# A change to a kernel

A Trainium2 kernel in Tile for eight cores. Each change is traced through the code before it is run; then its result is given, and at the end why.

## The inputs

From the reference program:

~~~python
D_MODEL = 1024
BATCH = 1
SEQ = 512
DEPTH = 2
CTX_LEN = 256
GRID_W = 64
RMS_EPS = 1e-6
D_FF = 4 * D_MODEL
RW_HEADS = 8
RW_HEAD_DIM = 64
RW_WIDTH = RW_HEADS * RW_HEAD_DIM
RW_DECAY_RANK = 64
RW_ICLR_RANK = 64
RW_GATE_RANK = 128
RW_VRES_RANK = 32
RW_GN_EPS = 64e-5
RW_SPLIT = (RW_WIDTH, 2 * RW_WIDTH, 3 * RW_WIDTH,
            3 * RW_WIDTH + RW_DECAY_RANK,
            3 * RW_WIDTH + 2 * RW_DECAY_RANK,
            3 * RW_WIDTH + 2 * RW_DECAY_RANK + RW_ICLR_RANK,
            3 * RW_WIDTH + 2 * RW_DECAY_RANK + 2 * RW_ICLR_RANK)
RW_COLS = 3 * RW_WIDTH + 2 * RW_DECAY_RANK + 2 * RW_ICLR_RANK + RW_GATE_RANK
GLA_HEADS = 4
GLA_DK = 64
GLA_DV = 128
GLA_KW = GLA_HEADS * GLA_DK
GLA_VW = GLA_HEADS * GLA_DV
GLA_QKV_W = 2 * GLA_KW + GLA_VW
GLA_GATE_RANK = 16
GLA_TAU = 16.0
GLA_CHUNK = 64
GLA_SPLIT = (GLA_QKV_W, GLA_QKV_W + GLA_GATE_RANK, GLA_QKV_W + 2 * GLA_GATE_RANK)
GLA_COLS = GLA_QKV_W + 2 * GLA_GATE_RANK + GLA_VW
~~~

The reference program's inputs, by name, type and shape, before any split over the cores:

~~~text
x: bfloat16 [1, 512, 1024]
c: bfloat16 [1, 1024]
ctx: bfloat16 [1, 256, 1024]
c_ctx: bfloat16 [1024]
w_in: bfloat16 [2, 1024, 5536]
rw_mu: bfloat16 [2, 1920]
rw_w0: bfloat16 [2, 2, 512]
rw_w_up: bfloat16 [2, 2, 64, 512]
rw_a0: bfloat16 [2, 2, 512]
rw_a_up: bfloat16 [2, 2, 64, 512]
rw_g_up: bfloat16 [2, 128, 512]
rw_k_k: bfloat16 [2, 512]
rw_k_a: bfloat16 [2, 512]
rw_r_k: bfloat16 [2, 8, 64]
rw_gn_w: bfloat16 [2, 512]
rw_gn_b: bfloat16 [2, 512]
rw_vres_down: bfloat16 [1, 512, 32]
rw_vres_up: bfloat16 [1, 32, 512]
rw_vres_bias: bfloat16 [1, 512]
rw_out: bfloat16 [2, 512, 1024]
gla_conv: bfloat16 [2, 3, 1024]
gla_alpha_up: bfloat16 [2, 2, 16, 256]
gla_alpha_bias: bfloat16 [2, 2, 256]
gla_norm_w: bfloat16 [2, 128]
gla_out: bfloat16 [2, 512, 1024]
merge_out: bfloat16 [2, 1024, 1024]
mlp_w1: bfloat16 [2, 1024, 4096]
mlp_w2: bfloat16 [2, 4096, 1024]
ada_w: bfloat16 [2, 1024, 6144]
ada_b: bfloat16 [2, 6144]
norm_mix_pre: bfloat16 [2, 1024]
norm_mix_post: bfloat16 [2, 1024]
norm_ffn_pre: bfloat16 [2, 1024]
norm_ffn_post: bfloat16 [2, 1024]
~~~

## The kernel

This version passes the check below. Parts that the changes do not touch are left out, as marked.

~~~python
import math
import concourse.bass as bass
import concourse.tile as tile
from concourse import mybir
BF = mybir.dt.bfloat16
F32 = mybir.dt.float32
AF = mybir.ActivationFunctionType
OP = mybir.AluOpType
GROUPS = [list(range(8))]
EIGHT = ("core_a", "core_b", "hbm")
DBG = None
def input_shard_spec():
# ... lines 13 to 38 left out
HALF = (slice(0, 64), slice(64, 128))
LAT = slice(0, 512)
CTX = slice(512, 768)
# ... lines 42 to 44 left out
        self.kern, self.engine, self.ins = kern, engine, ins
# ... lines 46 to 53 left out
class Kern:
    def __init__(self, tc, ins, outs):
        self.tc, self.nc, self.ins, self.out = tc, tc.nc, ins, outs[0]
# ... lines 57 to 66 left out
    def p2(self):
        return self.pp.tile([128, 1024], F32, name="p2", tag="p2", bufs=2)
    def p1(self):
        return self.pp.tile([128, 512], F32, name="p1", tag="p1", bufs=4)
    def mm(self, out, lhsT, rhs, start=True, stop=True):
        return self.nc.tensor.matmul(out, lhsT, rhs, start=start, stop=stop)
    def warm(self, n, behind=None):
        ps = self.p1()
# ... lines 75 to 78 left out
    def act(self, out, in_, func=AF.Copy, **kw):
        i = self.nc.scalar.activation(out, in_, func, **kw)
        if func in (AF.Tanh, AF.Ln):
            assert (func == AF.Tanh) == (self.tset == 0)
            self.after(i, self.tload, False)
            self.tops.append(i)
        return i
    def after(self, a, b, sync=True):
        c = mybir.DependencyClass.Sync if sync else mybir.DependencyClass.NoSync
        self.tc.add_manual_dep(a.ins, b.ins.name, mybir.DependencyInfo(c, mybir.DependencyReason.DATA), reason="order")
    tsets = ("exp_and_others", "natural_log_exp_and_others")
    def table(self, t, behind=()):
        i = self.nc.scalar.preload_act_table_set(self.tsets[t])
        for p in list(self.tops) + list(behind):
            self.after(i, p, False)
        self.tset, self.tload, self.tops = t, i, []
# ... lines 95 to 99 left out
    def allgather(self, dst, src, pat):
        with self.tc.collective(replica_groups=GROUPS, shared_outs=[dst], sems=1) as cc:
            n = cc.remote_dma_broadcast_einops(dst, src, remote_sem=cc.sems[0], repeat=pat)
            cc.wait_inc(cc.sems[0], n, acquire=[dst])
# ... lines 104 to 110 left out
        self.act(out, in_, AF.Ln, scale=scale, bias=b)
        self.tops.append(self.act(out, out, AF.Exp, scale=-0.5))
# ... lines 113 to 115 left out
    def consts(self):
# ... lines 117 to 123 left out
        self.idb = cp.tile([128, 128], BF, name="idb")
# ... lines 125 to 131 left out
    def consts_late(self):
# ... lines 133 to 148 left out
        selk = cp.tile([128, 2, 64], BF, name="selk")
# ... lines 150 to 152 left out
        self.selr, self.selk = selr, selk
        self.selgq = cp.tile([128, 2, 64], BF, name="selgq")
        self.selgk = cp.tile([128, 2, 64], BF, name="selgk")
# ... lines 156 to 173 left out
        self.fb = []
# ... lines 175 to 189 left out
        self.incg = cp.tile([128, 64], BF, name="incg")
        self.after(nc.vector.tensor_scalar(out=self.incg[:], in0=inc[:], scalar1=1.0 / 16, scalar2=None, op0=OP.mult), self.scins, False)
# ... lines 192 to 207 left out
        dv = nc.vector
        mDT = cp.tile([128, 64], BF, name="mDT")
        mMG = cp.tile([128, 128], BF, name="mMG")
        self.after(dv.scalar_tensor_tensor(out=mDT[:], in0=stx[:], scalar=-1.0, in1=m16[:], op0=OP.mult, op1=OP.mult), self.scins, False)
        self.after(dv.tensor_copy(out=mMG[:, 0:64], in_=stx[:]), self.scins, False)
        self.after(dv.tensor_copy(out=mMG[:, 64:128], in_=inc[:]), self.scins, False)
# ... lines 214 to 216 left out
        self.after(dv.tensor_tensor(out=mD[:], in0=stt[:], in1=m16[:], op=OP.mult), self.scins, False)
        self.after(dv.tensor_tensor(out=mL2[:], in0=stt[:], in1=m32[:], op=OP.mult), self.scins, False)
        self.after(dv.tensor_tensor(out=mL1[:], in0=mL2[:], in1=mD[:], op=OP.subtract), self.scins, False)
        self.after(dv.tensor_tensor(out=mL2[:], in0=stt[:], in1=mL2[:], op=OP.subtract), self.scins, False)
        self.mDT, self.mMG, self.mD, self.mL1, self.mL2 = mDT, mMG, mD, mL1, mL2
    def vecs_a(self):
        nc, ins = self.nc, self.ins
# ... lines 224 to 235 left out
    def silu_c(self):
        nc = self.nc
        ps = self.pp.tile([128, 2048], BF, name="pt", tag="p2", bufs=2)
# ... lines 239 to 241 left out
        th = self.cp.tile([128, 2, 8], F32, name="cth")
# ... lines 243 to 254 left out
        nc, ins, pid = self.nc, self.ins, self.pid
# ... lines 256 to 287 left out
    def layer_consts(self, l, behind=None):
# ... lines 289 to 302 left out
        pv = self.sp.tile([128, 8], F32, name="pv", tag="pv", bufs=2)
# ... lines 304 to 306 left out
        self.pv = pv
# ... lines 308 to 315 left out
        nc, ins, pid = self.nc, self.ins, self.pid
# ... lines 317 to 338 left out
        t2 = self.wp.tile([128, 8, 320], BF, name="wgate")
        for c0, n, col in ((256, 64, pid * 64 + 2976), (0, 256, pid * 256 + 3488)):
# ... lines 341 to 343 left out
        self.wgate = t2
    def load_small(self, l):
        nc, ins = self.nc, self.ins
        up = self.wp.tile([128, 128], BF, name="wup")
        us = self.wp.tile([128, 4, 64], BF, name="wus")
# ... lines 349 to 358 left out
        gu = self.wp.tile([128, 64], BF, name="wgu")
        nc.sync.dma_start(out=gu[:], in_=ins["rw_g_up"][l, :, :])
        self.gu = gu
        if l == 1:
            vd = self.wp.tile([128, 32], BF, name="wvd")
# ... lines 364 to 368 left out
    def load_tail(self, l, gate):
        nc, ins = self.nc, self.ins
# ... lines 371 to 374 left out
        wo = self.wp.tile([128, 8, 1024], BF, name="wo")
# ... lines 376 to 381 left out
        self.wo, self.wm, self.w1, self.w2 = wo, wm, w1, w2
# ... lines 383 to 389 left out
    def ada(self, l, behind=None):
        nc, aw = self.nc, self.aw
        mine = self.cp.tile([128, 6, 2], F32, name="mod_mine", tag="mod_mine%d" % l)
        ps = self.p1()
# ... lines 394 to 401 left out
        every = self.cp.tile([128, 8, 12], F32, name="mod_all", tag="mod_all%d" % l)
        self.allgather(every[:], mine[:].rearrange("p j a -> p (j a)"), "R p f -> S p R f")
        self.every = every
# ... lines 405 to 420 left out
    def rstd(self, src, n, scale=1.0):
# ... lines 422 to 424 left out
        ps = self.p1()
# ... lines 426 to 446 left out
    def residual(self, l, x, m, n, gain, scale=1.0):
# ... lines 448 to 458 left out
    def lowrank(self, h):
        ps = self.p1()
        p3 = ps[:].rearrange("p (j f) -> p j f", j=4)
        for j, c0 in enumerate((128, 256, 384, 768)):
# ... lines 463 to 469 left out
    def gather(self, h, n):
        ev = self.bp.tile([128, 2, 8, 4, 96], BF, name="every", tag="every", bufs=2)
        o = [ev[:, q] if n == 96 else ev[:, q, :, :, 0:n] for q in range(2)]
        with self.tc.collective(replica_groups=GROUPS, shared_outs=o, sems=2) as cc:
            w = [cc.remote_dma_broadcast_einops(o[q], h[:, 4 * q:4 * q + 4, 0:n], remote_sem=cc.sems[q], repeat="R p k f -> S p R k f") for q in range(2)]
# ... lines 475 to 479 left out
    def proj(self, ev, w, c0, m, k_tiles=8, ctx=True):
        ps = self.p2()
# ... lines 482 to 493 left out
    def projmix(self, ev, c0, m, cols, fb, big=False):
        w = self.wproj
        if big:
            pl = self.p2()
            pc = pl[:, 512:1024]
        else:
            pl, pc = self.p1(), self.p1()
# ... lines 501 to 504 left out
        for rows, col in cols:
            i = self.nc.vector.tensor_copy(out=self.seqv(fb[rows, LO:LO + 512]), in_=self.perm(pl[rows, 0:512], col))
            self.act(fb[rows, CO:CO + 256], pc[rows, 0:256])
        return i
    def mix(self, i, fb):
        ps = self.p2()
        for s, o in ((LAT, LO), (CTX, CO - 512)):
            for n, j in enumerate((1, 0, 2)):
                d = self.dg[:, i, 0 if (j == 2 and i < 4) else j, :]
                self.mm(ps[:, s], d, fb[:, s.start + o + j - 1:s.stop + o + j - 1], start=n == 0, stop=n == 2)
        return ps
# ... lines 516 to 519 left out
        return self.sp.tile(shape, dt, name=name, tag="i%d" % i)
    def mm768(self, ps, lhsT, rhs, m=128, po=0):
        for s in (LAT, CTX):
            self.mm(ps[po:po + m, s], lhsT, rhs[:, s])
    def quad(self, n, fn, chunks=range(12)):
        for c in chunks:
            for h in HALF:
                o, a, b = fn(h, c)
                self.mm(o, a, b)
    def logits(self, f, up, bias):
        ps = self.p2()
        for s in (LAT, CTX):
            w = (s.stop - s.start) // 64
            for h in HALF:
                self.mm(ps[h, s].rearrange("p (c n) -> p c n", n=64), self.e0[h, :],
                        self.us[h, bias, :].unsqueeze(1).broadcast_to([64, w, 64]), True, False)
            for c in range(s.start // 64, s.stop // 64):
                for h in HALF:
                    self.mm(ps[h, 64 * c:64 * c + 64], f[h, 64 * c:64 * c + 64], self.us[h, up, :], False, 64 * c + 64 == s.stop)
        return ps
    def cums(self, lw, mask):
        ps = self.p2()
        self.quad(64, lambda h, c: (ps[h, 64 * c:64 * c + 64], lw[h, c, :], mask[h, :]))
        return ps
    def lastv(self, ps, name):
        lam = self.sp.tile([128, 12], F32, name=name)
        v = self.c3(ps[:, 0:768])
        self.act(lam[0:64, 0:4].unsqueeze(2), v[0:64, 8:12, 63:64], AF.Exp)
        self.act(lam[0:64, 4:12].unsqueeze(2), v[0:64, 0:8, 63:64], AF.Exp)
        self.act(lam[64:128, :].unsqueeze(2), v[64:128, ::-1, 0:1], AF.Exp)
        return lam
    FW = [8, 9, 10, 11, 0, 1, 2, 3, 4, 5, 6, 7]
    BW = [11, 10, 9, 8, 7, 6, 5, 4, 3, 2, 1, 0]
    def c3(self, ap):
        return ap.rearrange("p (c t) -> p c t", t=64)
    def layer(self, l, x, hown, ev, stage):
        nc, sp = self.nc, self.sp
        dv, po = nc.vector, nc.gpsimd
        rcol, gcol = (l == 1), (l == 0)
        full = slice(0, 128)
        A0, A1 = HALF
        n = 96 if l == 0 else 64
        pv = self.pv
        fb = self.fb
        def t768(name, tag=None, dt=BF):
            return sp.tile([128, 768], dt, name=name, tag=tag or name)
        def t12(name, tag=None, dt=BF):
            return sp.tile([128, 12, 64], dt, name=name, tag=tag or name)
        vv, f_wd, f_ad, f_rk = t768("vv"), t768("f_wd"), t768("f_ad"), t768("f_rk")
        f_gd, f_gqk, ald = t768("f_gd"), t768("f_gqk"), t768("ald")
        def silu(out, ps, rows):
            th = t768("th", dt=F32)
            self.act(th[rows, :], ps[rows, 0:768], AF.Tanh, scale=0.5)
            dv.scalar_tensor_tensor(out=out[rows, :], in0=th[rows, :], scalar=1.0, in1=ps[rows, 0:768], op0=OP.add, op1=OP.mult)
        def flip(dst, src, neg=False):
            ps = self.p2()
            self.quad(64, lambda h, c: (ps[h, 64 * c:64 * c + 64], src(h, c), self.idb[h, h]))
            self.act(dst, self.c3(ps[:, 0:768]), AF.Copy, scale=-1.0 if neg else 1.0)
# ... lines 578 to 581 left out
                e.tensor_copy(out=o.rearrange("p (w r) -> p w r", r=8), in_=lat.rearrange("p r w -> p w r"))
            else:
                e.tensor_copy(out=o.rearrange("p (r w) -> p r w", w=64), in_=lat)
            e.tensor_copy(out=dst[:, co:co + 256].rearrange("p (r w) -> p r w", w=32), in_=stage[:, :, j, 64:96])
        def cat(t):
            return t[:].rearrange("p d c -> p (d c)")
        def sel(w, src):
            ps = self.p2()
            self.mm768(ps, w, src)
            return ps
        QR = sp.tile([128, 12, 2, 64], BF, name="QR")
        Kb, Bb = t12("Kb", "qs"), t12("Bb")
        kr, rd, rkp, kq, kk = t768("kr"), t768("rd"), t768("rkp"), t768("kq"), t768("kk")
# ... lines 595 to 602 stand in the diff
            return dv.tensor_copy(out=self.seqv(fb[i][rows, LO:LO + 512]), in_=self.perm(ps[rows, 0:512], col))
        def ctx_ev(i, ps):
            self.act(fb[i][:, CO:CO + 256], ps[:, 0:256])
        with self.tc.manual_schedule(engines={mybir.EngineType.PE, mybir.EngineType.Activation, mybir.EngineType.DVE}):
            pr, pc = self.p1(), self.p1()
            pj(0, 0, TL, pr, 512)
            gate = lat_ev(0, pr, full, rcol)
            pj(0, 0, TC, pc, 256)
            ctx_ev(0, pc)
            pl, pc = self.p1(), self.p1()
            pj(4, 512, TL, pl, 512)
            ps = self.mix(0, fb[0])
            dv.tensor_copy(out=f_rk[:], in_=ps[:, 0:768])
            pj(4, 512, TC, pc, 256)
            ctx_ev(4, pc)
            unstage(0, fb[1], LO, CO, rcol, dv)
            unstage(1, fb[2], LO, CO, rcol, dv)
            pk = sel(cat(self.kks), f_rk)
            self.act(kq[:], pk[:, 0:768], AF.Square)
            ps = sel(cat(self.selr), f_rk)
            self.act(rd[:], ps[:, 0:768])
            for rows, col in ((A0, rcol), (A1, gcol)):
                lat_ev(4, pl, rows, col)
            psq = sel(self.bdo[:], kq)
            kn = t768("kn", "GQ", F32)
            self.rsq(kn[:], psq[:, 0:768], 1.0, 1)
# ... lines 629 to 641 stand in the diff
            dv.tensor_scalar(out=ae[:], in0=tha[:], scalar1=0.5, scalar2=0.5, op0=OP.mult, op1=OP.add)
            pk = sel(cat(self.kks), f_rk)
            dv.tensor_tensor(out=kk[:], in0=pk[:, 0:768], in1=kn[:], op=OP.mult)
# ... lines 645 to 665 stand in the diff
        self.load_tail(l, gate)
        DT = t12("DT")
        HT = t12("HT")
        MG = sp.tile([128, 12, 128], BF, name="MG")
        X = t12("X", "lw")
        V = sp.tile([128, 12, 128], BF, name="V")
        ZQ = sp.tile([128, 12, 2, 64], BF, name="ZQ")
        Bt, Kt = t12("Bt"), t12("Kt")
        lg = t12("lg")
        ge2, ge3 = t768("ge2"), t768("ge3", "th2")
        st = {}
        def bc(m, k):
            return m[:].unsqueeze(1).broadcast_to([128, k, m.shape[1]])
        def qr(h, c):
            return QR[h, c, :, :].rearrange("p a t -> p (a t)")
        def copy(eng, out, in_):
            return self.act(out, in_) if eng == "a" else dv.tensor_copy(out=out, in_=in_)
        def four(name, g, lhsT, rhs):
            ps = st[name] = self.p1()
            self.quad(128, lambda h, c: (ps[h, 128 * (c - g):128 * (c - g) + 128], lhsT(h, c), rhs(h, c)), range(g, g + 4))
        def v_mm(g):
            four("v", g, lambda h, c: vv[:, 64 * c:64 * c + 64], lambda h, c: self.idv[:])
        def v_ev(g, eng):
            copy(eng, V[:, g:g + 4, :], st["v"][:].rearrange("p (c t) -> p c t", c=4))
        def m_mm(g):
            four("m", g, lambda h, c: Kb[h, c, :], qr)
        def m_ev(g, eng):
            copy(eng, MG[:, g:g + 4, :], st["m"][:].rearrange("p (c t) -> p c t", c=4))
            po.tensor_tensor(out=MG[:, g:g + 4, :], in0=MG[:, g:g + 4, :], in1=bc(self.mMG, 4), op=OP.mult)
        def f_mm(src):
            ps = st["f"] = self.p2()
            self.quad(64, lambda h, c: (ps[h, 64 * c:64 * c + 64], src(h, c), self.idb[h, h]))
        def f_ev(dst, eng, neg=False):
            p3 = self.c3(st["f"][:, 0:768])
            if neg:
# ... lines 701 to 720 stand in the diff
            p5 = self.mix(5, fb[5])
            yield
            th = t768("th", dt=F32)
            self.act(th[:], p5[:, 0:768], AF.Tanh, scale=0.5)
            p3 = self.mix(3, fb[3])
            yield
            dv.scalar_tensor_tensor(out=f_gqk[:], in0=th[:], scalar=1.0, in1=p5[:, 0:768], op0=OP.add, op1=OP.mult)
            thd = t768("thb")
# ... lines 729 to 787 stand in the diff
                dv.scalar_tensor_tensor(out=KV[:, i + 1, :], in0=KV[:, i, :], scalar=glam[:, i:i + 1], in1=KV[:, i + 1, :], op0=OP.mult, op1=OP.add)
                yield
        def outer():
            qs, ki = t12("qs", "kr"), t12("ki")
# ... lines 792 to 806 stand in the diff
            dv.tensor_tensor(out=qs[:], in0=self.c3(ps[:, 0:768]), in1=self.c3(ge2[:]), op=OP.mult)
            f_mm(lambda h, c: ki[h, c, :])
            yield
            f_ev(kt[:], "a")
            yield
            ps = self.p2()
            for i in range(12):
                for h, c in ((A0, self.FW[i]), (A1, self.BW[i])):
                    self.mm(ps[h, 64 * i:64 * i + 64], kt[h, c, :], V[h, c, 64:128])
            yield
            self.act(KV[:], self.c3(ps[:, 0:768]))
            st["gla"] = gla()
            ps = self.p2()
            self.quad(64, lambda h, c: (ps[h, 64 * c:64 * c + 64], ki[h, c, :], qs[h, c, :]))
            yield
            self.act(SC[:], self.c3(ps[:, 0:768]))
            po.tensor_tensor(out=SC[:], in0=SC[:], in1=bc(self.inc, 12), op=OP.mult)
            po.memset(gs2[A0, :, :], 0.0)
            pg = self.p2()
            for k in range(8):
                self.mm(pg[A1, 0:512], self.wgate[:, k, 256:320], self.evk(ev, k, TL), start=k == 0, stop=k == 7)
                yield
            self.act(gs2[A1, :, TL], pg[A1, 0:512].rearrange("p (s f) -> p s f", s=8))
        inn, out_ = inner(), outer()
        with self.tc.manual_schedule(engines={mybir.EngineType.PE, mybir.EngineType.Activation, mybir.EngineType.DVE}):
            ps = self.p2()
            self.quad(64, lambda h, c: (ps[h, 64 * c:64 * c + 64], QR[h, c, 0, :], Bb[h, c, :]))
            self.act(X[:], self.c3(ps[:, 0:768]))
            for g in range(0, 12, 4):
                ps = self.p1()
                self.quad(128, lambda h, c: (ps[h, 128 * (c - g):128 * (c - g) + 128], Bb[h, c, :], qr(h, c)), range(g, g + 4))
# ... lines 838 to 852 stand in the diff
            po.tensor_tensor(out=HT[:], in0=HT[:], in1=bc(self.inc, 12), op=OP.mult)
            for _ in inn:
                pass
            for g, e in ((0, "v"), (6, "a")):
                ps = self.p1()
                self.quad(64, lambda h, c: (ps[h, 64 * (c - g):64 * (c - g) + 64], MG[h, c, 0:64], V[h, c, 0:64]), range(g, g + 6))
                copy(e, ZQ[:, g:g + 6, 0, :], self.c3(ps[:, 0:384]))
            next(out_)
            UW = sp.tile([128, 12, 128], BF, name="UW")
            for g, e in ((0, "a"), (4, "v"), (8, "a")):
                ps = self.p1()
                self.quad(128, lambda h, c: (ps[h, 128 * (c - g):128 * (c - g) + 128], TT[h, c, :], ZQ[h, c, :, :].rearrange("p a t -> p (a t)")), range(g, g + 4))
                copy(e, UW[:, g:g + 4, :], ps[:].rearrange("p (c t) -> p c t", c=4))
            next(out_)
            Pm, Qb = t12("Pm", "lw"), t12("Qb", "f_wd")
            for s in (slice(0, 384), slice(384, 768)):
                a, z = s.start // 64, s.stop // 64
                ps = self.p1()
                for h in HALF:
                    self.mm(ps[h, 0:384].rearrange("p (c n) -> p c n", n=64), self.idb[h, h],
                            self.idb[h, h].unsqueeze(1).broadcast_to([64, 6, 64]), True, False)
                for c in range(a, z):
                    for h in HALF:
                        self.mm(ps[h, 64 * (c - a):64 * (c - a) + 64], UW[h, c, 64:128], Bt[h, c, :], False, c + 1 == z)
                self.act(Pm[:, a:z, :], self.c3(ps[:, 0:384]))
                ps = self.p1()
                for c in range(a, z):
                    for h in HALF:
                        o = ps[h, 64 * (c - a):64 * (c - a) + 64]
                        self.mm(o, Kt[h, c, :], V[h, c, 0:64], True, False)
                        self.mm(o, Bt[h, c, :], UW[h, c, 0:64], False, True)
                dv.tensor_copy(out=Qb[:, a:z, :], in_=self.c3(ps[:, 0:384]))
            next(out_)
            St = t12("St", "kf")
            po.memset(St[:, 0, :], 0.0)
            def steps(i):
                return ((A0, self.FW[i]), (A1, self.BW[i]))
            def seed(i):
                ps = self.p1()
                for h, c in steps(i):
                    self.mm(ps[h, 0:64], self.idb[h, h], Qb[h, c, :], True, False)
                return ps
            nxt = seed(0)
            for i in range(11):
                ps = nxt
                for h, c in steps(i):
                    last = self.mm(ps[h, 0:64], Pm[h, c, :], St[h, i, :], False, True)
# ... lines 900 to 902 left out
                next(st.get("gla", iter(())), None)
                next(out_, None)
                if i == 2:
                    Rp = t12("Rp", "tha")
                    pr = self.p2()
                    self.quad(64, lambda h, c: (pr[h, 64 * c:64 * c + 64], UW[h, c, 64:128], HT[h, c, :]))
                    dv.tensor_tensor(out=Rp[:], in0=self.c3(pr[:, 0:768]), in1=QR[:, :, 1, :], op=OP.add)
            for _ in out_:
                next(st["gla"], None)
            for _ in st["gla"]:
                pass
        glam, KV, qs, SC = (st[k] for k in ("glam", "KV", "qs", "SC"))
        Gb = t12("Gb", "lg")
        Sc = t12("Sc", "e3")
        dv.tensor_copy(out=Sc[A0, 8:12, :], in_=St[A0, 0:4, :])
        self.act(Sc[A1, 6:12, :], St[A1, 5::-1, :])
        self.act(Sc[A1, 0:6, :], St[A1, 11:5:-1, :])
        dv.tensor_copy(out=Sc[A0, 0:8, :], in_=St[A0, 4:12, :])
        po.memset(Gb[A0, 8, :], 0.0)
        po.memset(Gb[A1, 11, :], 0.0)
        for e, h, o, i in ((dv, A0, slice(9, 12), slice(0, 3)), (dv, A0, slice(0, 8), slice(3, 11)), (po, A1, slice(0, 11), slice(10, None, -1))):
            g = glam[h, i]
            e.tensor_tensor(out=Gb[h, o, :], in0=KV[h, i, :], in1=g.unsqueeze(2).broadcast_to([64, g.shape[1], 64]), op=OP.mult)
        gg_ = sp.tile([128, 8, 96], BF, name="gg_")
        self.alltoall(gg_[:, :, 0:n], st["gs2"][:, :, 0:n], "R p S f -> S p R f")
        nh = 6 if l == 0 else 4
        hw = 64 * nh
        bon, gg = self.p1(), self.p1()
# ... lines 931 to 933 left out
        for i, h in enumerate(HALF):
            self.mm(bon[h, 0:hw], self.rkw[:], rkp[:, hw * i:hw * i + hw])
            self.mm(gg[h, 0:hw], self.gu[:], f_gd[:, hw * i:hw * i + hw])
            po.tensor_copy(out=vh[h, 0:hw], in_=vv[A0, hw * i:hw * i + hw])
        dv.tensor_tensor(out=bv[:, 0:hw], in0=bon[:, 0:hw], in1=vh[:, 0:hw], op=OP.mult)
        dv.tensor_scalar(out=bv[:, 0:hw], in0=bv[:, 0:hw], scalar1=self.gnb, scalar2=None, op0=OP.add)
        self.act(gsb[:, 0:hw], gg[:, 0:hw])
        yr, yg = self.p1(), self.p1()
        groups = {}
        def ymm(ps, c, lhsT, rhs, last=False):
# ... lines 944 to 946 left out
            i = self.mm(ps[h, o:o + 64], lhsT, rhs, key not in groups, last)
            grp = groups.setdefault(key, [])
            if grp:
                self.after(i, grp[0], False)
            if last:
                for j in grp[1:]:
                    self.after(i, j, False)
# ... lines 954 to 957 left out
        for c in range(2 * nh):
            ymm(yr, c, UW[:, c, 0:64], HT[:, c, :])
        for c in range(2 * nh):
            ymm(yr, c, Sc[:, c, :], Rp[:, c, :], c in ends)
        for c in range(2 * nh):
            ymm(yg, c, V[:, c, 64:128], SC[:, c, :])
        for c in range(2 * nh):
            ymm(yg, c, Gb[:, c, :], qs[:, c, :], c in ends)
        ysend = sp.tile([128, 8, 96], BF, name="ysend", tag="f_ad")
        def put(rows, col, fn):
            if l == 0:
                if col:
                    fn(ysend[rows, :, 0:48], A0, lambda ap: ap[A0, 0:384].rearrange("p (w r) -> p r w", r=8))
                    fn(ysend[rows, :, 48:64], A1, lambda ap: ap[A1, 0:128].rearrange("p (w r) -> p r w", r=8))
                else:
                    fn(ysend[rows, 0:6, 0:64], A0, lambda ap: ap[A0, 0:384].rearrange("p (r w) -> p r w", w=64))
                    fn(ysend[rows, 6:8, 0:64], A1, lambda ap: ap[A1, 0:128].rearrange("p (r w) -> p r w", w=64))
                fn(ysend[rows, :, 64:96], A1, lambda ap: ap[A1, 128:384].rearrange("p (r w) -> p r w", w=32))
# ... lines 976 to 981 left out
        yb = sp.tile([128, 384], BF, name="yb", tag="Bb")
        dv.tensor_copy(out=yb[:, 0:hw], in_=yr[:, 0:hw])
        yc = self.p1()
        self.mm(yc[:, 0:hw], self.cen[:], yb[:, 0:hw])
        ysq = sp.tile([128, 384], BF, name="ysq", tag="e1")
        self.act(ysq[:, 0:hw], yc[:, 0:hw], AF.Square)
        var = self.p1()
        last = self.mm(var[:, 0:hw], self.om[:], ysq[:, 0:hw])
        rv = sp.tile([128, 384], F32, name="rv", tag="th")
        self.rsq(rv[:, 0:hw], var[:, 0:hw], 1.0, 2)
        yn = sp.tile([128, 384], F32, name="yn", tag="GQ")
        ym = sp.tile([128, 384], BF, name="ym", tag="ge2")
        dv.tensor_tensor(out=yn[:, 0:hw], in0=yc[:, 0:hw], in1=rv[:, 0:hw], op=OP.mult)
        dv.scalar_tensor_tensor(out=ym[:, 0:hw], in0=yn[:, 0:hw], scalar=self.gnw, in1=bv[:, 0:hw], op0=OP.mult, op1=OP.add)
        lasts = []
        put(A1, gcol, lambda o, h, s: lasts.append(self.act(o, s(yg))))
        rwkv = []
        put(A0, rcol, lambda o, h, s: rwkv.append(dv.tensor_tensor(out=o, in0=s(gsb), in1=s(ym), op=OP.mult)))
        gs = self.bp.tile([128, 8, 2, 96], BF, name="gsend", tag="stage")
        self.table(0, lasts)
# ... lines 1002 to 1008 stand in the diff
            rows = full
            pg = self.p2()
            for s in ([LAT, CTX] if l == 0 else [LAT]):
                f = slice(0, 64) if s is LAT else slice(64, 96)
                for k in range(8):
                    i = self.mm(pg[rows, s], self.wgate[:, k, 128 * j:128 * j + 128], self.evk(ev, k, f), start=k == 0, stop=k == 7)
# ... lines 1015 to 1021 stand in the diff
        ya = sp.tile([128, 8, 96], BF, name="ya", tag="ki")
        self.alltoall(ya[:, :, 0:n], ysend[:, :, 0:n], "R p S f -> S p R f")
        gm = sp.tile([128, 8, 2, 96], BF, name="gm")
        self.alltoall(gm[:, :, :, 0:n], gs[:, :, :, 0:n], "R p S k f -> S p R k f")
        self.tail(l, x, gm, sg, ya, n)
    def tail(self, l, x, gm, sg, ya, n):
        nc, sp = self.nc, self.sp
        A1 = slice(64, 128)
        pv = self.pv
        tg = gm[:].rearrange("p r k f -> p (r k) f")
        sq = sp.tile([128, 8, 96], BF, name="sq", tag="sq")
        nc.vector.tensor_tensor(out=sq[A1, :, 0:n], in0=ya[A1, :, 0:n], in1=ya[A1, :, 0:n], op=OP.mult)
        ps = self.p1()
        p3 = ps[:].rearrange("p (r f) -> p r f", f=128)
        for g in range(4):
            self.mm(p3[:, g, 0:n], self.og[A1, :], sq[A1, 2 * g, 0:n], True, False)
            og = self.mm(p3[:, g, 0:n], self.og[A1, :], sq[A1, 2 * g + 1, 0:n], False, True)
        rg = sp.tile([128, 4, 96], F32, name="rg", tag="ZQ")
        self.rsq(rg[A1, :, 0:n], p3[A1, 0:4, 0:n], 1.0 / 128, 0)
        self.table(0)
        self.act(tg[:, :, 0:n], tg[:, :, 0:n], AF.Tanh, scale=0.5)
        self.table(1)
        t = sp.tile([128, 8, 96], F32, name="tm", tag=("Gs", "QR")[self.alt()])
        nc.vector.tensor_tensor(out=t[A1, :, 0:n], in0=ya[A1, :, 0:n], in1=sg[A1, :, 0:n], op=OP.mult)
        t4 = t[A1, :, :].rearrange("p (g j) f -> p g j f", j=2)
        yg = sp.tile([128, 8, 96], BF, name="yg", tag="qs")
        y4 = yg[A1, :, :].rearrange("p (g j) f -> p g j f", j=2)
        for j in range(2):
# ... lines 1050 to 1058 stand in the diff
                if j > 1:
# ... lines 1060 to 1066 stand in the diff
        for q in range(2):
            a, b = slice(4 * q, 4 * q + 4), slice(8 + 4 * q, 12 + 4 * q)
# ... lines 1069 to 1075 stand in the diff
        pm = self.p2()
        pm3 = pm[:].rearrange("p (r f) -> p r f", f=128)
        for j in range(8):
            for k in range(8):
                self.mm(pm3[:, j, 0:n], self.wm[:, k, 128 * j:128 * j + 128], z[k // 4][:, k % 4, 0:n], start=k == 0, stop=k == 7)
        self.residual(l, x, pm3[:, :, 0:n], n, 2, scale=0.5)
        if l == 0:
            self.dbg("xmid", x[:])
        h2 = self.modulate(l, x, n, 3, 4)
        if l == 0:
            self.fold(1, self.hins)
        self.warm(14 if n == 96 else 11, self.rins)
        ev = self.gather(h2, n)
        ctx = n == 96
        hid = [sp.tile([128, 768], BF, name="hid", tag=t) for t in ("ae", "e3", "kk", "e1")]
        nt = 768 if ctx else 512
        for j in range(4):
            ps = self.proj(ev, self.w1, 128 * j, 128, ctx=ctx)
            r = sp.tile([128, 768], BF, name="relu", tag=("Bt", "Kt")[j % 2])
            self.act(r[:, 0:nt], ps[:, 0:nt], AF.Relu)
            nc.vector.tensor_tensor(out=hid[j][:, 0:nt], in0=r[:, 0:nt], in1=r[:, 0:nt], op=OP.mult)
        send = [self.bp.tile([128, 8, 4, 96], BF, name="msend", tag="stage"),
                self.bp.tile([128, 8, 4, 96], BF, name="msend", tag="every", bufs=2)]
        recv = [None, None]
        for j in range(8):
            ps = self.p2()
            for s in ([LAT, CTX] if ctx else [LAT]):
                for k in range(4):
                    i = self.mm(ps[:, s], self.w2[:, k, 128 * j:128 * j + 128], hid[k][:, s], start=k == 0, stop=k == 3)
# ... lines 1105 to 1109 left out
            if j % 4 == 3:
                if q == 0:
                    r = recv[q] = self.bp.tile([128, 8, 4, 96], BF, name="mrecv", tag="every", bufs=2)
                else:
                    r = recv[q] = self.wp.tile([128, 8, 4, 96], BF, name="mrecv1", tag="w1")
                if ctx:
                    self.alltoall(r[:].rearrange("p r k f -> p r (k f)"), send[q][:].rearrange("p r k f -> p r (k f)"), "R p S f -> S p R f")
                else:
                    self.alltoall(r[:, :, :, 0:n], send[q][:, :, :, 0:n], "R p S k f -> S p R k f")
        pf = self.p2()
        pf3 = pf[:].rearrange("p (r f) -> p r f", f=128)
        for q in range(2):
            for r in range(8):
                j = self.mm(pf3[:, 4 * q:4 * q + 4, 0:n], self.idb[:], recv[q][:, r, :, 0:n], start=r == 0, stop=r == 7)
                self.after(j, i, False)
# ... lines 1125 to 1127 left out
    def inverse(self, X, DT, slot):
        nc, sp = self.nc, self.sp
        shp = [128, 12, 64]
        tags = {'D': 'f_wd', 'L1': 'tha', 'L2': 'kf', 'TT0': 'f_ad', 'P2': 'kq', 'P2T': 'ae', 'P4': 'e1', 'TT1': 'kk', 'P4T': 'e3'}
        def nt(name, tag=None):
            return sp.tile(shp, BF, name=name, tag=tags[tag or name])
        def bc(m, k=12):
            return m.unsqueeze(1).broadcast_to([128, k, 64])
        D, L1, L2, TT = nt("D"), nt("L1"), nt("L2"), nt("TT0")
        nc.vector.tensor_tensor(out=D[:], in0=X[:], in1=bc(self.mD[:]), op=OP.mult)
        nc.gpsimd.tensor_tensor(out=L1[:], in0=X[:], in1=bc(self.mL1[:]), op=OP.mult)
        nc.gpsimd.tensor_tensor(out=L2[:], in0=X[:], in1=bc(self.mL2[:]), op=OP.mult)
        nc.vector.tensor_tensor(out=TT[:], in0=DT[:], in1=bc(self.ids[:]), op=OP.add)
        def prod(out, lhsT, rhs, eng, add=None):
            for g in (0, 6):
                ps = self.p1()
# ... lines 1144 to 1174 stand in the diff
        self.tset, self.tload, self.tops = 0, nc.scalar.preload_act_table_set(self.tsets[0]), []
        self.pid = nc.partition_id()
        self.vecs_a()
        self.consts()
        self.silu_c()
        self.consts_late()
        self.vecs_b()
        self.vecs_at()
        self.ada(0)
        x = self.cp.tile([128, 8, 96], F32, name="xres")
        ps = self.pp.tile([128, 16, 128], BF, name="pxt", tag="p2", bufs=2)
        for k in range(8):
            nc.tensor.transpose(ps[:, k, 0:96], self.xr[:, 128 * k:128 * k + 128], self.idb[0:96, 0:96])
# ... lines 1188 to 1190 left out
        self.table(1)
# ... lines 1192 to 1209 left out
        ps = self.p2()
# ... lines 1211 to 1215 left out
        xa = self.wp.tile([64, 8, 1024], BF, name="xa", tag="wo")
        self.allgather(xa[:], xo[:], "R p f -> S p R f")
        nc.sync.dma_start(out=self.out[0, :, :].rearrange("(r p) f -> p r f", p=64), in_=xa[:])
~~~

## The check

Each version is built for the chip and then run in the instruction-level simulator with its race detector on. The run must end, and the outputs must be finite and agree with the reference within bounds. A version can fail by a data race, a semaphore race, a deadlock, NaN or inf, wrong values, a read of memory that it has not written, or a refusal by the build. The simulator fills memory that was never written with NaN and refuses most reads of bytes that still belong to an earlier tile. Tile gives a tile its slot at its first write; tiles of one tag take their slots in the order in which the code first writes them, while other ready work may be reordered; a deadlock over slots is found when the kernel is built.

## Change 1, to the kernel above

~~~diff
--- before.py
+++ after.py
@@ -595,8 +595,8 @@
         e1, e2, e3 = t768("e1"), t768("e2"), t768("e3")
         kf, ae, tha = t768("kf"), t768("ae"), t768("tha")
         lw = t12("lw")
-        def pj(i, c0, f, ps, o):
-            for k in range(8):
+        def pj(i, c0, f, ps, o, ks=range(8)):
+            for k in ks:
                 self.mm(ps[:, 0:o], self.wproj[:, k, c0:c0 + 128], self.evk(ev, k, f), start=k == 0, stop=k == 7)
         TL, TC = slice(0, 64), slice(64, 96)
         def lat_ev(i, ps, rows, col):
@@ -629,13 +629,15 @@
             self.table(0)
             p_wd = self.mix(1, fb[1])
             self.act(f_wd[:], p_wd[:, 0:768], AF.Tanh)
-            pq = self.p1()
-            pj(5, 640, TL, pq, 512)
             p_ad = self.mix(2, fb[2])
             dv.tensor_copy(out=f_ad[:], in_=p_ad[:, 0:768])
+            pq = self.p1()
+            pj(5, 640, TL, pq, 512, range(0, 4))
             ps = self.logits(f_wd, 0, 2)
             thw = t768("thw", dt=F32)
             self.act(thw[:], ps[:, 0:768], AF.Tanh, scale=0.5)
+            pj(5, 640, TL, pq, 512, range(4, 8))
+            lat_ev(5, pq, full, gcol)
             ps = sel(self.up[:], f_ad)
             self.act(tha[:], ps[:, 0:768], AF.Tanh, scale=0.5, bias=pv[:, 1:2])
             dv.tensor_scalar(out=lw[:], in0=self.c3(thw[:]), scalar1=1.0, scalar2=-0.5 * math.exp(-0.5), op0=OP.add, op1=OP.mult)
@@ -645,21 +647,16 @@
             ps = self.cums(lw, self.inc)
             self.act(e3[:], ps[:, 0:768], AF.Exp, scale=-1.0)
             ps1 = self.cums(lw, self.stx)
+            pq2 = self.p1()
+            pj(5, 640, TC, pq2, 256)
             self.act(e1[:], ps1[:, 0:768], AF.Exp)
             self.act(e2[:], ps[:, 0:768], AF.Exp)
+            ctx_ev(5, pq2)
             dv.tensor_tensor(out=ae[:], in0=ae[:], in1=e3[:], op=OP.mult)
             dv.tensor_tensor(out=Bb[:], in0=self.c3(kk[:]), in1=self.c3(ae[:]), op=OP.mult)
             dv.tensor_tensor(out=QR[:, :, 0, :], in0=self.c3(kk[:]), in1=self.c3(e1[:]), op=OP.mult)
             dv.tensor_tensor(out=QR[:, :, 1, :], in0=self.c3(rd[:]), in1=self.c3(e2[:]), op=OP.mult)
             lam = self.lastv(ps, "lam")
-            pv4 = self.mix(4, fb[4])
-            thv = t768("th", dt=F32)
-            if l == 1:
-                vtmp = t768("vtmp", "Bt")
-                vf_ = sp.tile([64, 768], F32, name="vvf", tag="UW")
-                dv.tensor_copy(out=vtmp[A0, :], in_=pv4[A0, 0:768])
-            pq2 = self.p1()
-            pj(5, 640, TC, pq2, 256)
         if l == 0:
             self.load_gate(0, gate)
             self.ada_load(1, gate)
@@ -701,20 +698,19 @@
                 self.act(dst, p3, AF.Copy, scale=-1.0)
             else:
                 copy(eng, dst, p3)
+        def keys():
+            dv.tensor_scalar(out=kf[:], in0=tha[:], scalar1=pv[:, 2:3], scalar2=pv[:, 3:4], op0=OP.mult, op1=OP.add)
+            dv.tensor_tensor(out=kr[:], in0=st["selk"][:, 0:768], in1=kf[:], op=OP.mult)
+            dv.tensor_tensor(out=Kb[:], in0=self.c3(kr[:]), in1=self.c3(e3[:]), op=OP.mult)
+            po.tensor_tensor(out=rkp[:], in0=rd[:], in1=kr[:], op=OP.mult)
         def inner():
             self.act(thv[A1, :], pv4[A1, 0:768], AF.Tanh, scale=0.5)
-            if l == 0:
-                dv.tensor_copy(out=vv[A0, :], in_=pv4[A0, 0:768])
-            else:
-                self.act(vf_[:], pv4[A0, 0:768])
+            self.act(vv[A0, :] if l == 0 else vf_[:], pv4[A0, 0:768])
+            st["selk"] = sel(cat(self.selk), f_rk)
+            yield
             dv.scalar_tensor_tensor(out=vv[A1, :], in0=thv[A1, :], scalar=1.0, in1=pv4[A1, 0:768], op0=OP.add, op1=OP.mult)
-            lat_ev(5, pq, full, gcol)
-            ctx_ev(5, pq2)
-            ps = sel(cat(self.selk), f_rk)
-            dv.tensor_tensor(out=kr[:], in0=ps[:, 0:768], in1=kf[:], op=OP.mult)
             yield
-            dv.tensor_tensor(out=Kb[:], in0=self.c3(kr[:]), in1=self.c3(e3[:]), op=OP.mult)
-            po.tensor_tensor(out=rkp[:], in0=rd[:], in1=kr[:], op=OP.mult)
+            keys()
             if l == 0:
                 self.vfirst = self.cp.tile([64, 768], BF, name="vfirst")
                 po.tensor_copy(out=self.vfirst[:], in_=vv[A0, :])
@@ -729,59 +725,75 @@
             self.act(thd[:], p3[:, 0:768], AF.Tanh, scale=0.5)
             po.tensor_scalar(out=f_gd[:], in0=thd[:], scalar1=0.5, scalar2=0.5, op0=OP.mult, op1=OP.add)
             m_mm(0)
-            yield
-            m_ev(0, "a")
-            m_mm(4)
-            yield
-            m_ev(4, "a")
-            m_mm(8)
-            yield
-            m_ev(8, "a")
-            if l == 1:
+            if l == 0:
+                self.table(1)
+                gps = self.logits(ald, 1, 3)
+                yield
+                l2 = t768("l2", "GQ", F32)
+                self.act(l2[:], gps[:, 0:768], AF.Abs)
+                self.act(l2[:], l2[:], AF.Exp, scale=-1.0)
+                m_ev(0, "v")
+                m_mm(4)
+                v_mm(0)
+                yield
+                self.act(l2[:], l2[:], AF.Ln, bias=1.0)
+                m_ev(4, "a")
+                v_ev(0, "v")
+                m_mm(8)
+                v_mm(4)
+                yield
+                dv.scalar_tensor_tensor(out=lg[:].rearrange("p c t -> p (c t)"), in0=gps[:, 0:768], scalar=0.0, in1=l2[:], op0=OP.min, op1=OP.subtract)
+                m_ev(8, "a")
+                v_ev(4, "v")
+                v_mm(8)
+                f_mm(lambda h, c: QR[h, c, 0, :])
+                yield
+                v_ev(8, "a")
+                f_ev(ZQ[:, :, 1, :], "a")
+                f_mm(lambda h, c: Bb[h, c, :])
+                yield
+            else:
                 ps = self.p2()
-                for s in (LAT, CTX):
+                def vres(s):
                     for r in range(8):
                         self.mm(ps[0:64, s], self.vu[:], vda[:, r, s], start=r == 0, stop=r == 7)
-                    yield
+                f_mm(lambda h, c: QR[h, c, 0, :])
+                yield
+                m_ev(0, "v")
+                vres(LAT)
+                m_mm(4)
+                yield
+                m_ev(4, "a")
+                f_ev(ZQ[:, :, 1, :], "a")
+                vres(CTX)
+                m_mm(8)
+                yield
                 tv = sp.tile([64, 768], F32, name="tv", tag="th")
                 dvt = sp.tile([64, 768], F32, name="dv", tag="GQ")
                 vfr = self.vfirst
                 self.act(tv[:], ps[0:64, 0:768], AF.Tanh, scale=0.5, bias=pv[0:64, 4:5])
                 dv.tensor_tensor(out=self.seqv(dvt[:, 0:512]), in0=self.perm(vfr[:, 0:512], rcol), in1=self.seqv(vf_[:, 0:512]), op=OP.subtract)
                 dv.tensor_tensor(out=dvt[:, 512:768], in0=vfr[:, 512:768], in1=vf_[:, 512:768], op=OP.subtract)
-            self.table(1)
-            gps = self.logits(ald, 1, 3)
-            yield
-            if l == 1:
+                m_ev(8, "a")
+                self.table(1)
+                f_mm(lambda h, c: Bb[h, c, :])
+                yield
                 dv.scalar_tensor_tensor(out=dvt[:], in0=tv[:], scalar=1.0, in1=dvt[:], op0=OP.add, op1=OP.mult)
                 dv.scalar_tensor_tensor(out=vv[A0, :], in0=dvt[:], scalar=0.5, in1=vf_[:], op0=OP.mult, op1=OP.add)
-            l2 = t768("l2", "GQ", F32)
-            self.act(l2[:], gps[:, 0:768], AF.Abs)
-            self.act(l2[:], l2[:], AF.Exp, scale=-1.0)
-            f_mm(lambda h, c: QR[h, c, 0, :])
-            yield
-            self.act(l2[:], l2[:], AF.Ln, bias=1.0)
-            f_ev(ZQ[:, :, 1, :], "v")
-            v_mm(0)
-            yield
-            dv.scalar_tensor_tensor(out=lg[:].rearrange("p c t -> p (c t)"), in0=gps[:, 0:768], scalar=0.0, in1=l2[:], op0=OP.min, op1=OP.subtract)
-            v_ev(0, "a")
-            v_mm(4)
-            yield
-            v_ev(4, "a")
-            v_mm(8)
-            pc = self.cums(lg, self.incg)
-            yield
-            v_ev(8, "v")
-            self.act(ge3[:], pc[:, 0:768], AF.Exp, scale=-1.0)
-            f_mm(lambda h, c: Bb[h, c, :])
-            yield
-            self.act(ge2[:], pc[:, 0:768], AF.Exp)
-            st["glam"] = self.lastv(pc, "glam")
-            f_ev(Bt[:], "a", True)
-            f_mm(lambda h, c: Kb[h, c, :])
-            yield
-            f_ev(Kt[:], "v")
+                gps = self.logits(ald, 1, 3)
+                yield
+                f_ev(Bt[:], "a", True)
+                l2 = t768("l2", "GQ", F32)
+                v_mm(0)
+                v_ev(0, "v")
+                v_mm(4)
+                v_ev(4, "a")
+                v_mm(8)
+                v_ev(8, "v")
+                self.act(l2[:], gps[:, 0:768], AF.Abs)
+                self.act(l2[:], l2[:], AF.Exp, scale=-1.0)
+                self.act(l2[:], l2[:], AF.Ln, bias=1.0)
+                dv.scalar_tensor_tensor(out=lg[:].rearrange("p c t -> p (c t)"), in0=gps[:, 0:768], scalar=0.0, in1=l2[:], op0=OP.min, op1=OP.subtract)
         def gla():
             glam, KV = st["glam"], st["KV"]
             for i in range(10):
@@ -792,15 +804,24 @@
             kt, SC = t12("kt", "e2"), t12("SC")
             KV = t12("KV", "GQ", F32)
             st.update(qs=qs, SC=SC, KV=KV)
-            ps = sel(cat(self.selgk), f_gqk)
             gs2 = st["gs2"] = sp.tile([128, 8, 96], BF, name="gsend2", tag="thb2")
+            if l == 0:
+                f_ev(Bt[:], "a", True)
+            pc = self.cums(lg, self.incg)
+            f_mm(lambda h, c: Kb[h, c, :])
             if l == 0:
                 pg = self.p1()
                 for k in range(8):
                     self.mm(pg[A1, 0:256], self.wgate[:, k, 256:320], self.evk(ev, k, TC), start=k == 0, stop=k == 7)
             yield
+            f_ev(Kt[:], "v")
+            self.act(ge3[:], pc[:, 0:768], AF.Exp, scale=-1.0)
+            self.act(ge2[:], pc[:, 0:768], AF.Exp)
+            st["glam"] = self.lastv(pc, "glam")
             if l == 0:
                 self.act(gs2[A1, :, TC], pg[A1, 0:256].rearrange("p (s f) -> p s f", s=8))
+            ps = sel(cat(self.selgk), f_gqk)
+            yield
             dv.tensor_tensor(out=ki[:], in0=self.c3(ps[:, 0:768]), in1=self.c3(ge3[:]), op=OP.mult)
             ps = sel(cat(self.selgq), f_gqk)
             yield
@@ -838,15 +859,22 @@
                 p3 = ps[:].rearrange("p (c t) -> p c t", c=4)
                 dv.tensor_tensor(out=DT[:, g:g + 4, :], in0=p3[:, :, 0:64], in1=bc(self.mDT, 4), op=OP.mult)
                 self.act(HT[:, g:g + 4, :], p3[:, :, 64:128], AF.Copy, scale=-1.0)
-            dv.tensor_scalar(out=kf[:], in0=tha[:], scalar1=pv[:, 2:3], scalar2=pv[:, 3:4], op0=OP.mult, op1=OP.add)
+            pv4 = self.mix(4, fb[4])
+            thv = t768("th", dt=F32)
             if l == 1:
-                ps = self.p2()
-                for s in (LAT, CTX):
-                    self.mm(ps[0:32, s], self.vd[A0, :], vtmp[A0, s])
-                vds = sp.tile([32, 768], BF, name="vds", tag="Kt")
-                dv.tensor_copy(out=vds[:], in_=ps[0:32, 0:768])
-                vda = self.bp.tile([32, 8, 768], BF, name="vda", tag="every", bufs=2)
-                self.allgather(vda[:], vds[:], "R p f -> S p R f")
+                vtmp = t768("vtmp", "Bt")
+                vf_ = sp.tile([64, 768], F32, name="vvf", tag="UW")
+                self.act(vtmp[A0, :], pv4[A0, 0:768])
+                def vdown():
+                    ps = self.p2()
+                    for s in (LAT, CTX):
+                        self.mm(ps[0:32, s], self.vd[A0, :], vtmp[A0, s])
+                    vds = sp.tile([32, 768], BF, name="vds", tag="Kt")
+                    self.act(vds[:], ps[0:32, 0:768])
+                    vda = self.bp.tile([32, 8, 768], BF, name="vda", tag="every", bufs=2)
+                    self.allgather(vda[:], vds[:], "R p f -> S p R f")
+                    return vda
+                vda = vdown()
             unstage(3, ald, 0, 512, gcol, po)
             unstage(2, fb[3], LO, CO, rcol, po)
             TT = self.inverse(X, DT, lambda: next(inn, None))
@@ -1002,7 +1030,7 @@
         sg = sp.tile([128, 8, 96], F32, name="sg", tag="UW")
         self.sgins = self.act(sg[A1, :, 0:n], gg_[A1, :, 0:n], AF.Tanh, scale=0.5)
         self.table(1)
-        i = dv.scalar_tensor_tensor(out=sg[A1, :, 0:n], in0=sg[A1, :, 0:n], scalar=1.0, in1=gg_[A1, :, 0:n], op0=OP.add, op1=OP.mult)
+        i = sgi = dv.scalar_tensor_tensor(out=sg[A1, :, 0:n], in0=sg[A1, :, 0:n], scalar=1.0, in1=gg_[A1, :, 0:n], op0=OP.add, op1=OP.mult)
         for j in rwkv:
             self.after(i, j, False)
         for j in (0, 1):
@@ -1015,7 +1043,7 @@
                     self.after(i, last, False)
                     self.glast = i
                 e = copy("v", gs[:, :, j, f], pg[rows, s].rearrange("p (s f) -> p s f", s=8))
-                self.after(e, rwkv[-1], False)
+                self.after(e, sgi, False)
         if l == 0:
             self.load_proj(1, gate)
             self.load_gate(1, gate)
@@ -1050,9 +1078,9 @@
             nc.vector.scalar_tensor_tensor(out=y4[:, :, j, 0:n], in0=t4[:, :, j, 0:n], scalar=pv[A1, 5 + j:6 + j],
                                            in1=rg[A1, :, 0:n], op0=OP.mult, op1=OP.mult)
         pa = self.p2()
-        pb = self.p2()
+        pb = [self.p1(), self.p1()]
         pa3 = pa[:].rearrange("p (r f) -> p r f", f=128)
-        pb3 = pb[:].rearrange("p (r f) -> p r f", f=128)
+        pb3 = [t[:].rearrange("p (r f) -> p r f", f=128) for t in pb]
         for j in range(8):
             for r in range(8):
                 i = self.mm(pa3[:, j, 0:n], self.wo[0:64, r, 128 * j:128 * j + 128], ya[0:64, r, 0:n], start=r == 0, stop=r == 7)
@@ -1060,7 +1088,7 @@
                     self.after(i, og, False)
         for j in range(8):
             for r in range(8):
-                self.mm(pb3[:, j, 0:n], self.wo[A1, r, 128 * j:128 * j + 128], yg[A1, r, 0:n], start=r == 0, stop=r == 7)
+                self.mm(pb3[j // 4][:, j % 4, 0:n], self.wo[A1, r, 128 * j:128 * j + 128], yg[A1, r, 0:n], start=r == 0, stop=r == 7)
         z1 = sp.tile([128, 8, 96], F32, name="tm", tag=("Gs", "QR")[self.alt()])
         z2 = sp.tile([128, 8, 96], F32, name="z2", tag="V")
         z = [sp.tile([128, 4, 96], BF, name="z", tag=t) for t in ("SC", "e2")]
@@ -1069,7 +1097,7 @@
             nc.vector.scalar_tensor_tensor(out=z1[:, a, 0:n], in0=tg[:, a, 0:n], scalar=1.0, in1=pa3[:, a, 0:n], op0=OP.add, op1=OP.mult)
         for q in range(2):
             a, b = slice(4 * q, 4 * q + 4), slice(8 + 4 * q, 12 + 4 * q)
-            nc.vector.scalar_tensor_tensor(out=z2[:, a, 0:n], in0=tg[:, b, 0:n], scalar=1.0, in1=pb3[:, a, 0:n], op0=OP.add, op1=OP.mult)
+            nc.vector.scalar_tensor_tensor(out=z2[:, a, 0:n], in0=tg[:, b, 0:n], scalar=1.0, in1=pb3[q][:, :, 0:n], op0=OP.add, op1=OP.mult)
             self.zins = nc.vector.tensor_tensor(out=z[q][:, :, 0:n], in0=z1[:, a, 0:n], in1=z2[:, a, 0:n], op=OP.add)
         if l == 0:
             self.ada(1, self.zins)
@@ -1144,31 +1172,45 @@
                 for i in range(g, g + 6):
                     for h in HALF:
                         r = self.idb[h, h] if rhs is None else rhs[h, i, 0:64]
-                        self.mm(ps[h, 64 * (i - g):64 * (i - g) + 64], lhsT[h, i, 0:64], r)
+                        o = ps[h, 64 * (i - g):64 * (i - g) + 64]
+                        self.mm(o, lhsT[h, i, 0:64], r, True, not (eng == "va" and g))
+                        if eng == "va" and g:
+                            self.mm(o, self.idb[h, h], add[h, i, 0:64], False, True)
                 p3 = self.c3(ps[:, 0:384])
                 o = out[:, g:g + 6, :]
-                if add is not None:
+                if eng == "va" and g:
+                    self.act(o, p3)
+                elif add is not None:
                     nc.vector.tensor_tensor(out=o, in0=p3, in1=add[:, g:g + 6, 0:64], op=OP.add)
                 elif eng == "a":
                     self.act(o, p3)
                 else:
                     nc.vector.tensor_copy(out=o, in_=p3)
-            slot()
             return out
         P2 = prod(nt("P2"), DT, D, "a")
         P2T = prod(nt("P2T"), D, DT, "v")
+        slot()
+        T1 = prod(nt("TT1"), P2, TT, "v", add=TT)
+        slot()
         P4 = prod(nt("P4"), P2T, P2, "a")
-        T1 = prod(nt("TT1"), P2, TT, "v", add=TT)
         P4T = prod(nt("P4T"), P2, P2T, "a")
+        slot()
         T2 = prod(nt("TT2", "TT0"), P4, T1, "v", add=T1)
         P8 = prod(nt("P8", "P2"), P4T, P4, "a")
-        T3 = prod(nt("TT3", "TT1"), P8, T2, "v", add=T2)
+        slot()
+        T3 = prod(nt("TT3", "TT1"), P8, T2, "va", add=T2)
+        slot()
         T = prod(nt("Ta", "P2T"), T3, None, "a")
         Y = prod(nt("Ya", "P4"), L1, T3, "v")
-        T4 = prod(nt("TT4", "TT0"), T, Y, "v", add=T3)
+        slot()
+        T4 = prod(nt("TT4", "TT0"), T, Y, "va", add=T3)
+        slot()
         T = prod(nt("Tb", "P4T"), T4, None, "a")
         Y = prod(nt("Yb", "P2"), L2, T4, "v")
-        return prod(nt("TT5", "TT1"), T, Y, "v", add=T4)
+        slot()
+        T5 = prod(nt("TT5", "TT1"), T, Y, "va", add=T4)
+        slot()
+        return T5
     def body(self):
         nc = self.nc
         self.mod = [None, None]
~~~

### Trace

1. The diff, in order.
- `pj` gains `ks`. `pq` moves after `p_ad` and its matmuls split into k 0..3 and 4..7. `lat_ev(5, ...)` and `ctx_ev(5, ...)` move into the first scheduled block. `pv4`, `thv`, `vtmp` and `vf_` leave that block.
- A new `keys()` writes `kf`, `kr`, `Kb` and `rkp`. `inner` is resequenced and splits by layer, touching tags p1, p2, GQ, th and ZQ.
- `outer` takes over `cums(lg)`, the `Kb` transpose, `ge3`, `ge2` and `glam`.
- Before `inverse`, the `kf` line goes; `mix(4)`, `vtmp` and `vdown()` come in.
- `sgi` replaces `rwkv[-1]` as an ordering target. `pb` becomes two p1 tiles.
- `inverse` gets an accumulating "va" path and explicit `slot()` calls.

2. Split `pj(5)`. `start=k == 0` fires at k=0 and `stop=k == 7` at k=7. Between the halves, `logits` writes a p2 tile in other banks, so no foreign start flag clears the bits of `pq`; the Trainium skill's PSUM page confines that clear to one bank. `lat_ev(5, pq, ...)` follows k=7. Closed.

3. `pq2` and the p2 pair. `ps` and `ps1` hold both p2 slots while `pq2` takes a p1 slot. `ctx_ev(5, pq2)` reads it on ScalarE after the `e1` and `e2` activations, whose inputs are already issued on PE. Nothing waits on a later instruction.

4. The inner generator against `slot()`, l=0. Slots follow P2T, T1, P4T, P8, T3, Y(a), T4, Y(b) and T5: nine. Yields follow `selk`, the `vv[A1]` write, `p5`, `p3`, `gps`, `m4/v0`, `m8/v4`, `v8/f(QR)` and `f(Bb)`: nine. The last `st["f"]` is drained by the first `next(out_)`, through `f_ev(Bt[:], "a", True)`. The counts agree.

5. p2 pressure in that sequence. Trip 1: `pv4` and `selk` are live. Trip 2: the `vv[A1]` operation ends `pv4`. Trip 3: `keys()` ends `selk`, then `p5` is written. Trip 4: `p3` joins `p5`. Trip 5: both are read before `gps`. At most two are live. For p1, trip 6 leaves `m4` and `v0` held while T4 uses the other two. Two slots suffice if a free one can be taken out of rotation; the starting version held `pq` across more than four later p1 tiles, so it can.

6. "va" accumulation. For g=6, `self.mm(o, lhsT, r, True, False)` is followed by `self.mm(o, self.idb[h, h], add[h, i, 0:64], False, True)` on the same 64 columns. Each pair finishes before the next column's start flag, so a cleared bit elsewhere in the bank is not needed again. With `idb[h, h]` as stationary operand the product is `add`. Values hold.

7. `kf`, moved into `keys()`. Who has tag `kf` before its first write? `kf, ae, tha = t768("kf"), ...` only names the tile; a slot comes at the first write. The removed line `dv.tensor_scalar(out=kf[:], in0=tha[:], ...)` stood before `self.inverse(...)`. The only write is now in `keys()`, reached at the third `slot()`, after P4T.

8. Other users of that tag. The unchanged table in `inverse` has `'L2': 'kf'` and `'L1': 'tha'`. L2's first write is `nc.gpsimd.tensor_tensor(out=L2[:], in0=X[:], ...)`, at the head of `inverse`, before any `slot()`. In code order the tag is first written by L2, then by `kf`, then by `St`. In the starting version it was `kf`, then L2: L2's GpSimd write could wait for the `kr` multiply in trip 1, since GpSimd is not in the `manual_schedule` engine list.

9. Is there a second slot? `sp` is created in unprinted lines, but `pv` in that pool asks for `bufs=2` explicitly, and the many shared tags (`tha`, `kf`, `GQ`, `th`) fit a default of one. The printed code points to one slot.

10. Following the wait. `kf`'s write on VectorE needs L2 released. L2's only reader is `Y = prod(nt("Yb", "P2"), L2, T4, "v")`, near the end of `inverse`. Its rhs is T4. T4 needs T3 and Y(a), T3 needs T2, and T2 is written by `nc.vector.tensor_tensor(out=o, in0=p3, in1=add[...], op=OP.add)` right after the third slot. VectorE is in the `manual_schedule` list, so that add stays behind the `kf` write. Chain: `kf` write → L2 release → Yb matmuls → T4 → T3 → T2 adds → behind the `kf` write on VectorE. That is a cycle.

11. Can anything break it? Could `kf` take the slot before L2? First writes of one tag go in code order, and L2's comes first. Could VectorE run T2 early? The scheduled block fixes its order. L1 adds a tie: its tag `tha` is freed only once `keys()` has read `tha`, so the GpSimd L1 write waits behind the stuck instruction as well. The cycle is present in layer 0 already.

12. Remaining places, briefly. l=1: `vtmp` (tag Bt), `vds` (Kt) and `vf_` (UW) are written and read before `Bt`, `Kt` and `UW` first appear; `vda` is bound before `inner` reads it. `dvt` is consumed before `l2` takes GQ. `KV` follows `lg`, the last reader of `l2`. `pb3[q][:, :, 0:n]` is 128 by 4 by n, matching `z2[:, a, 0:n]`. `sgi` is issued before the copies that follow it. None of these gives an earlier failure.

13. Weighing. The tag cycle on `kf`/L2 depends on no timing: code order gives L2 the slot, and the VectorE order puts the holder's release behind the waiter. Slot deadlocks are found at build time, so this should show before any value is computed. The residual doubt is the unprinted default buffer count of `sp`. The forecast is a deadlock.

Verdict before the run: it deadlocks (chance of passing: 5 in 100).

### Result

The version deadlocked.

~~~text
concourse.bass_interp.DeadlockException: Deadlock detected!
Tile wgu_2754 (needed by I-2755, InstDMACopy from kernel.py::360) is waiting for a slot of tag 'wgu' (without tag= or offset=, a tile's tag is its name) of pool 'wts' (bufs=1); all of that tag's slots are held by wgu_458.
Tile wus_2742 (needed by I-2753, InstDMACopy from kernel.py::357) is waiting for a slot of tag 'wus' (without tag= or offset=, a tile's tag is its name) of pool 'wts' (bufs=1); all of that tag's slots are held by wus_446.
Tile L1_819 (needed by I-823, InstTensorTensor from kernel.py::1166) is waiting for a slot of tag 'tha' of pool 'seq' (bufs=1); all of that tag's slots are held by tha_509.
Tile P4T_948 (needed by I-962, InstActivation from kernel.py::80) is waiting for a slot of tag 'e3' of pool 'seq' (bufs=1); all of that tag's slots are held by e3_506.
Tile kf_507 (needed by I-977, InstTensorScalarPtr from kernel.py::702) is waiting for a slot of tag 'kf' (without tag= or offset=, a tile's tag is its name) of pool 'seq' (bufs=1); all of that tag's slots are held by L2_820.
Tile wgate_2043 (needed by I-2044, InstDMACopy from kernel.py::341) is waiting for a slot of tag 'wgate' (without tag= or offset=, a tile's tag is its name) of pool 'wts' (bufs=1); all of that tag's slots are held by wgate_720.
If the tiles on a line above must be live at the same time, raise bufs= for their tag or give some of them another tag.
Core 0, ins I-976, InstActivation from kernel.py::80 deadlocked waiting for instruction I-962, InstActivation from kernel.py::80 to start in instruction I-976
Core 0, ins I-978, InstTensorTensor from kernel.py::703 deadlocked waiting for instruction I-977, InstTensorScalarPtr from kernel.py::702 to complete in instruction I-978
Core 0, ins I-979, InstTensorTensor from kernel.py::704 deadlocked waiting for instruction I-978, InstTensorTensor from kernel.py::703 to complete in instruction I-979
[cut]
~~~

## Trying a fix

Steps 8 to 11 found it: kf_507, needed by I-977 at line 702, waits for L2_820, the one holder of tag kf. L1_819 on tha_509 and P4T_948 on e3_506 wait behind keys(). Writing kf before inverse puts it ahead of L2.

~~~diff
--- before.py
+++ after.py
@@ -700,5 +700,4 @@
                 copy(eng, dst, p3)
         def keys():
-            dv.tensor_scalar(out=kf[:], in0=tha[:], scalar1=pv[:, 2:3], scalar2=pv[:, 3:4], op0=OP.mult, op1=OP.add)
             dv.tensor_tensor(out=kr[:], in0=st["selk"][:, 0:768], in1=kf[:], op=OP.mult)
             dv.tensor_tensor(out=Kb[:], in0=self.c3(kr[:]), in1=self.c3(e3[:]), op=OP.mult)
@@ -860,4 +859,5 @@
                 dv.tensor_tensor(out=DT[:, g:g + 4, :], in0=p3[:, :, 0:64], in1=bc(self.mDT, 4), op=OP.mult)
                 self.act(HT[:, g:g + 4, :], p3[:, :, 64:128], AF.Copy, scale=-1.0)
+            dv.tensor_scalar(out=kf[:], in0=tha[:], scalar1=pv[:, 2:3], scalar2=pv[:, 3:4], op0=OP.mult, op1=OP.add)
             pv4 = self.mix(4, fb[4])
             thv = t768("th", dt=F32)
~~~

The early write takes slot kf first and frees tha for L1; L2 then waits only for the kr multiply in keys(), far ahead of its reader Yb. P4T still waits on ScalarE for the Kb multiply, but that one hangs on selk, kf and e3, all earlier, so no cycle remains there. The generator and slot() counts stay nine. Residual risk lies in left-out lines and in a second fault of the large resequencing that the build stop hid. Chance of passing: 80 in 100.

The patched version passed the check.

The pass confirms that the early `kf` write cures the deadlock; the patched version was not run on a chip. P4T's wait for `e3` still ends only with the `Kb` multiply inside `keys()`, which stands after P4T in code order, and the pass shows that this wait alone closes no cycle. The patch gives up one part of the change, the `kf` write inside `keys()`; that write stands again before `inverse`, and everything else stays.

## Why change 1 failed

Tiles of one tag take the slot in the code order of their first writes, and with `bufs=1` the later one waits for every use of the earlier. The first rule is stated with the check; the message shows the second, with `L2_820` holding the one slot that `kf_507` waits for. Before the change the `kf` write stood ahead of `inverse`, so `kf` had the slot first. Its last reader, the `kr` multiply, ran in the first trip and needed nothing from `L2`.

On a chip. The build stops while the instructions are being ordered, so no program exists and nothing reaches a chip.

The trace in hindsight. The forecast was right. Steps 7, 8 and 10 decided it and hold: the moved `kf` write, `L2` first on its tag, and Yb as the only reader of `L2`. The recounts hold too: nine `slot()` calls, nine yields in `inner` for l=0, and `keys()` at the third call.

Step 9 rested on unprinted lines for the slot count; the message settles it as one. Step 11's remark on `L1` is borne out by the `tha` entry. The trace left out P4T's wait for `e3`; it hung on the same `kf` write, and the patched version passes with that wait still in place. Step 5 leans on how Tile picks a free p1 slot. The patched version passed with those tiles in the same order, so no deadlock came from there.

To carry over. When a write is moved later, into or past a call, list every tile in that call that shares its tag, and check whether any use of the one now written first waits on the moved write, through data or through the order of an engine.
